# A change to a kernel

A Trainium2 kernel in raw Bass. Each change is traced through the code before it is run; then its result is given, and at the end why.

## The inputs

From the reference program:

~~~python
D_MODEL = 1024
BATCH = 1
SEQ = 1024
DEPTH = 2
CHUNK = 64
N_META = 16
Q_BLOCK = 128
A_HEADS = 4
A_DH = 64
A_DV = 2 * A_DH
A_QK = A_HEADS * 2 * A_DH
A_W = A_HEADS * A_DV
B_HEADS = 8
B_DH = 64
B_W = B_HEADS * B_DH
EVEN_W = A_W + B_W
EVEN_SPLITS = (A_QK, A_QK, A_W, A_W, B_W, B_W, B_W, B_W)
EVEN_IN = 2 * A_QK + 2 * A_W + 4 * B_W
C_HEADS = 8
C_NOPE = 128
C_ROPE = 64
C_DV = 128
C_QK = C_NOPE + C_ROPE
Q_LORA = 512
KV_LORA = 256
C_W = C_HEADS * C_DV
ODD_SPLITS = (Q_LORA, KV_LORA, C_ROPE, C_W)
ODD_IN = Q_LORA + KV_LORA + C_ROPE + C_W
ROPE_THETA = 10000.0
LN_EPS = 1e-5
RMS_EPS = 1e-6
ALPHA = (2.0 * DEPTH) ** 0.25
BETA = (8.0 * DEPTH) ** -0.25
N_EVEN = (DEPTH + 1) // 2
N_ODD = DEPTH // 2
kernel_name = "hybrid_diff_stickbreak_mla_streaming"
_drawn_inputs = setup_inputs
def setup_inputs(seed: int = 0) -> dict:
    key = jax.random.key(seed)
    k = jax.random.split(key, 18)
    n = jax.random.normal
    f32 = jnp.float32
    return {
        "x": n(k[0], (BATCH, SEQ, D_MODEL), f32),
        "meta": n(k[1], (N_META, D_MODEL), f32),
        "ln_g": 1.0 + 0.02 * n(k[2], (DEPTH, D_MODEL), f32),
        "ln_b": 0.02 * n(k[3], (DEPTH, D_MODEL), f32),
        "ev_w_in": n(k[4], (N_EVEN, D_MODEL, EVEN_IN), f32) * D_MODEL ** -0.5,
        "ev_w_out": n(k[5], (N_EVEN, EVEN_W, D_MODEL), f32) * (EVEN_W ** -0.5 * BETA),
        "ev_lam_q1": 0.1 * n(k[6], (N_EVEN, A_DH), f32),
        "ev_lam_k1": 0.1 * n(k[7], (N_EVEN, A_DH), f32),
        "ev_lam_q2": 0.1 * n(k[8], (N_EVEN, A_DH), f32),
        "ev_lam_k2": 0.1 * n(k[9], (N_EVEN, A_DH), f32),
        "ev_subln": 1.0 + 0.02 * n(k[10], (N_EVEN, A_DV), f32),
        "od_w_in": n(k[11], (N_ODD, D_MODEL, ODD_IN), f32) * D_MODEL ** -0.5,
        "od_q_norm": 1.0 + 0.02 * n(k[12], (N_ODD, Q_LORA), f32),
        "od_w_uq": n(k[13], (N_ODD, Q_LORA, C_HEADS * C_QK), f32) * Q_LORA ** -0.5,
        "od_kv_norm": 1.0 + 0.02 * n(k[14], (N_ODD, KV_LORA), f32),
        "od_w_ukv": n(k[15], (N_ODD, KV_LORA, C_HEADS * (C_NOPE + C_DV)), f32) * KV_LORA ** -0.5,
        "od_w_out": n(k[16], (N_ODD, C_W, D_MODEL), f32) * (C_W ** -0.5 * BETA),
    }
def setup_inputs(seed=0):
    import zlib
    import numpy as np
    out = dict(_drawn_inputs(seed))
    spreads = {}
    factors = {'meta': 4.227,
     'ev_lam_q1': 64.0,
     'ev_lam_k1': 6.28,
     'ev_lam_q2': 4.479,
     'ev_lam_k2': 8.0,
     'ev_subln': 8.0,
     'od_q_norm': 8.0,
     'od_w_uq': 2.98,
     'od_kv_norm': 8.0}
    for name, (base, spread) in spreads.items():
        noise = np.random.default_rng([zlib.crc32(name.encode()), seed]).standard_normal(out[name].shape)
        drawn = base * np.exp(spread * noise) if base else spread * noise
        out[name] = jnp.asarray(drawn.astype(out[name].dtype))
    for name, factor in factors.items():
        out[name] = (out[name] * factor).astype(out[name].dtype)
    return out
~~~

## The kernel

This version passes the check below. Parts that the changes do not touch are left out, as marked.

~~~python
import concourse.bass as bass
from concourse import mybir
from collections import namedtuple
from contextlib import ExitStack
import math
import numpy as np
F32 = mybir.dt.float32
F32R = mybir.dt.float32r
BF16 = mybir.dt.bfloat16
ALU = mybir.AluOpType
ACT = mybir.ActivationFunctionType
AX_X = mybir.AxisListType.X
META, SEQ, D = 16, 1024, 1024
TOK = META + SEQ
KD = D // 128
CHUNK = 64
CHUNKS = [(0, 352), (352, 344), (696, 344)]
# ... lines 18 to 20 left out
A_UNITS, B_UNITS, HEADS = 4, 4, 8
UNITS = A_UNITS + B_UNITS
# ... lines 23 to 30 left out
QL_T, KVL_T = 4, 2
# ... lines 32 to 48 left out
def proj_cols(s):
    c0, w = CHUNKS[s[3]]
    return (META, w - META) if s[1] in ("g1", "qn", "qr") and s[3] == 0 else (c0, w)
# ... lines 52 to 64 left out
NO_HI = ("v0", "vn", "cq", "ckv")
# ... lines 66 to 83 left out
GROUPS, TSTEPS = make_groups()
# ... lines 85 to 92 left out
def chunk_of(i):
    q0, _ = query_cols(i)
    return next(c for c, (c0, w) in enumerate(CHUNKS) if q0 + 128 <= c0 + w)
# ... lines 96 to 98 left out
def queries(u, chunks):
    qn = proj("qn", u)[chunks]
# ... lines 101 to 142 left out
BEFORE, WITHIN = [before_attention(n) for n in range(2)], [in_attention(n) for n in range(2)]
PROJ = [s for s in BEFORE[0] + WITHIN[0] + BEFORE[1] + WITHIN[1] if s[0] == "P"]
TILES = [[s[1:3] for s in BEFORE[n] + WITHIN[n] if s[0] == "P" and s[1] != "rms0" and s[3] == 0] for n in range(2)]
O_STEPS = [("O", 0, b) for b in [META_Q] + list(range(NB))] + [("O", 1, b) for b in range(NB)]
# ... lines 147 to 149 left out
STATIONARY = WEIGHTS
# ... lines 151 to 158 left out
class Lines:
# ... lines 160 to 165 left out
    def put(self, engine, line, step, ns, after=(), tail=0, table=None):
        self.lines.setdefault((engine, line), []).append((step, ns, [k for k in after if k], tail, table))
# ... lines 168 to 177 left out
    def run(self):
        while True:
# ... lines 180 to 196 left out
            step, ns, _, tail, table = self.lines[engine, line].pop(0)
# ... lines 198 to 211 left out
def weave(layer):
    L = Lines(len(TURN_BANKS[layer]), "exp" if layer else None)
# ... lines 214 to 220 left out
        c0, w = CHUNKS[c]
# ... lines 222 to 231 left out
    def evacuated(s):
        return ("dve", s) if s in within else None
    for n, s in enumerate(s_steps):
        _, t, m, c = s
        g, i, slot = TSTEPS[t]
        _, kind, u, head, _ = GROUPS[g]
        chunks = score_chunks(i)
        w = chunks[c][1]
        after = [freed(s_steps[n - len(banks)])] if n >= len(banks) else []
        if m == 0 and c == 0 and head == 0:
            cq = chunk_of(i)
# ... lines 243 to 272 left out
    for g in groups:
        _, kind, u, head, blocks = GROUPS[g]
        turns = turns_of(blocks)
        for k, tiles in enumerate(turns):
# ... lines 277 to 287 left out
            step = ("T", g, k)
# ... lines 289 to 325 left out
        kind, u = WEIGHTS[n]
# ... lines 327 to 331 left out
            stored = [("sp", ("Y", unit_groups(layer, UNITS - 2)[-1]))]
# ... lines 333 to 341 left out
    for at, k in enumerate(WO_ORDER[layer]):
        gone = ("pe", within[-1]) if layer == 0 or k < QL_T else ("pe", ("P", "vn", HEADS - 1, 2)) if k < QL_T + KVL_T else None
        pre_x = unit_groups(0, UNITS - 2)[-1]
        pre_x = ("pe", ("X", pre_x, len(turns_of(GROUPS[pre_x][4])) - 1))
        if layer == 0 and k < EARLY_WO:
            gone = last_score(UNITS - 2, 2) if k < 2 else pre_x
        if layer and k >= QL_T + KVL_T:
            gone = last_score(HEADS - 4, 2)
        y_in = ("sp", ("LW", n0 + 1)) if layer and k < QL_T else None
# ... lines 351 to 357 left out
    if layer == 0:
        for k in range(3):
            v = ("VT", 0, 0, k)
            L.put("pe", "V", v, 330, [], 170)
# ... lines 362 to 367 stand in the diff
        before = [read(within[turn[s] - 2])] if turn[s] >= 2 else []
        ready = []
        end = []
        if kind == "rms0":
            L.put("pe", "p", s, 4 * pe_ns(w), before + [("act", ("SQ", u))], 170)
        else:
# ... lines 374 to 377 left out
            if kind in ("q0", "qn", "qr") and u >= 1:
                end = [last_score(u - 1, c)]
            if kind in ("v0", "vn") and u >= 1:
                end = [("pe", ("VT", layer, u - 1, 2))]
            steps = 3 * KT_OF[kind]
            for j in range(steps):
                L.put("pe", "p", s if j == steps - 1 else (*s, j), pe_ns(w),
                      (before + ready if j == 0 else []) + (end if j == steps - 1 else []), 170)
        a, d = {"k0": (700, 870), "q0": (700, 870), "g0": (360, 440), "g1": (360, 440), "rms0": (0, 580),
                "kn": (360, 440), "qn": (360, 440), "qr": (1450, 2700)}.get(kind, (0, 440))
        if kind not in NO_HI:
            wait = []
            if kind == "g0" and c == 0 and u >= 1:
                wait = [("dve", ("P", "rms0", u - 1, 2)) if u - 1 < A_UNITS else ("pool", ("Y", unit_groups(0, u - 1)[-1]))]
            if kind == "qr":
                older = [r for r in within[:turn[s]] if r[1] == "qr"]
                wait = [evacuated(older[-1])] if older else []
            table = {"g0": "exp" if u < A_UNITS else "sigmoid", "rms0": "log"}.get(kind)
            if kind == "rms0":
                L.put("act", "P", ("R", *s), 460, [("pe", s)], 100, "log")
                if c == 2:
                    L.put("act", "P", s, 950, [("act", ("R", *s))], 100, "exp")
# ... lines 400 to 409 stand in the diff
            old = unit_groups(layer, u - 2)[-1] if u >= 2 else None
# ... lines 411 to 420 left out
    o_ready = [("pool", ("V", WEIGHT_AT["y", O_AT[first_o]])), evacuated(within[-1])]
    split = [(WO_OWNER[layer][k], ("WO", layer, k)) for k in OUT_TILES[layer]]
    for n, o in enumerate(FILLS[layer]):
# ... lines 424 to 429 left out
        if layer:
            L.put("sp", "O", o, 200, [last_score(HEADS - 2, 2), ("pool", ("V", n0))], 5000)
# ... lines 432 to 449 left out
    for layer in range(2):
# ... lines 451 to 469 left out
ORDER = make_orders()
assert max(n for n, s in enumerate(ORDER["dve"]) if s[0] == "S" and kind_of(s[1]) == "A") < \
    ORDER["dve"].index(("C", FIRST_B))
WO_AT = {(n, k): [s for s in ORDER[WO_OWNER[n][k]] if s[0] == "WO"].index(("WO", n, k)) + 1
         for n in range(2) for k in range(KD)}
PTURN = {s: n for n, s in enumerate(PROJ)}
N_CONSTS = 6
SLOT = {s: n % 2 for n, s in enumerate(STATIONARY)}
TURN_BEFORE, TURN_BANK = {}, {}
_bank_turns = {}
for _s in PROJ:
    TURN_BANK[_s] = PTURN[_s] % 2
    TURN_BEFORE[_s] = _bank_turns.get(TURN_BANK[_s])
    _bank_turns[TURN_BANK[_s]] = PTURN[_s]
# ... lines 484 to 489 left out
Q_COPY = count_before(PROJ, lambda s: s[1] in ("q0", "qr"))
# ... lines 491 to 497 stand in the diff
    if _s[0] == "S":
# ... lines 499 to 503 left out
for _s in ORDER["act"]:
# ... lines 505 to 509 left out
for _s in ORDER["pe"]:
# ... lines 511 to 539 left out
GATED = {g: n + 1 for n, g in enumerate(g for g in B_GROUPS if GROUPS[g][3] == 1)}
# ... lines 541 to 544 left out
STORES = [s for s in ORDER["sp"] if s[0] in ("F", "Y")]
STORE_AT = {s: n for n, s in enumerate(STORES)}
LAT_SUMS = [(kind, c, j) for kind, c in LAT_NORMS for j in range(LAT_TILES[kind])]
LAT_SQ_AT = {s: n for n, s in enumerate(LAT_SUMS)}
# ... lines 549 to 554 stand in the diff
                 qnorm, kvnorm, dist, masks, rope, out):
    yd = nc.dram_tensor("y_scratch", (2, UNITS, 128, TOK), F32, kind="Internal").ap()
    gd = nc.dram_tensor("gate_scratch", (HEADS, 128, TOK), F32, kind="Internal").ap()
    hd = nc.dram_tensor("h1_scratch", (SEQ, D), F32, kind="Internal").ap()
    ctx = ExitStack()
    with ctx:
# ... lines 561 to 628 left out
        kpe = sb("kpe", [128, TOK], F32R, st)
        rtmp = sb("rtmp", [128, 2, 352], F32, st)
        kpe2 = sb("kpe2", [128, TOK], F32R, st)
        lsq = rtmp
# ... lines 633 to 642 left out
        lat = {"ncq": (0, QL_T, 1), "nckv": (QL_T, KVL_T, 1 + QL_T)}
# ... lines 644 to 647 left out
        def weights_of(layer, rows, g, slot, a, b):
            if layer == 0:
                return pb[rows, g % 2, slot, a:b]
# ... lines 651 to 657 stand in the diff
            y_done y_half y_evac ln_stats ln_root h_ready h_half h_last h_stored_0 h_stored_1
            act_step dve_step pool_step""".split()
        S = {n: sem(n) for n in names}
        def raw_out(layer, k):
            return pre[k // 2][:, k % 2, :] if layer == 0 and k < EARLY_WO else woraw[:, 1, k, 0:D]
        def lat_bank(kind, c):
            return bank[(2 if kind == "ncq" else 5) + c]
# ... lines 665 to 699 left out
        LAST0 = last_turn("g0", UNITS - 1)
        LAST1 = last_turn("qn", HEADS - 1)
# ... lines 702 to 707 left out
        def _(sp):
# ... lines 709 to 725 left out
            def out_weight(layer, k):
                if layer == 0 and k == 0:
                    sp.wait_ge(S["s_done"], S_CHUNK[GROUP_STEPS[unit_groups(0, UNITS - 2)[-1]][-1], 0, 2] + 1)
# ... lines 729 to 733 left out
                if layer and k == QL_T:
                    sp.wait_ge(S["proj_done"], last_turn("vn", HEADS - 1) + 1)
                if k == (0 if layer else EARLY_WO):
                    sp.wait_ge(S["proj_done"], (LAST1 if layer else LAST0) + 1)
# ... lines 738 to 740 left out
            for n, (k0, kn, c0, w) in enumerate(X_PIECES):
# ... lines 742 to 750 left out
            for s in ORDER["sp"]:
# ... lines 752 to 755 left out
                if s[0] == "P":
                    if s == ("P", "cq", 0, 0):
                        sp.wait_ge(S["tr_lo"], T_TURN[("O", 0, NB - 1), 1] + 1)
# ... lines 759 to 765 stand in the diff
                        u = s[1]
                        sp.wait_ge(S["unit_done"], u + 1)
# ... lines 768 to 777 left out
                if s[0] == "L":
                    if s[1] == 0:
                        all_arrived(sp, "g_stored", HEADS)
                    else:
                        sp.wait_ge(S["o_evac"], unit_groups(1, s[1] - 1)[-1] + 1)
                    sp.dma_start(gate1[:, META:TOK], gd[s[1], :, META:TOK]).then_inc(S["g_loaded"], 16)
# ... lines 784 to 790 stand in the diff
                    sp.dma_start(g_, lng[layer:layer + 1, :].to_broadcast([128, D])).then_inc(S["lnp_in"], 16)
                    sp.dma_start(b_, lnb[layer:layer + 1, :].to_broadcast([128, D])).then_inc(S["lnp_in"], 16)
                if s[0] == "O":
# ... lines 794 to 801 left out
                    elif layer:
                        sp.wait_ge(S["s_done"], S_CHUNK[GROUP_STEPS[unit_groups(1, HEADS - 2)[-1]][-1], 0, 2] + 1)
# ... lines 804 to 811 left out
        def _(pool):
            step = [0]
# ... lines 814 to 827 left out
            def split_weights(upto):
                while split_[0] <= min(upto, len(WEIGHTS) - 1):
# ... lines 830 to 833 left out
                    if i >= 2:
                        before = STATIONARY[i - 2]
                        if before[0] == "y":
                            pool.wait_ge(S["y_done"], before[1] + 1)
                        else:
                            pool.wait_ge(S["proj_done"], last_turn(*before) + 1)
# ... lines 840 to 865 left out
            def clear_meta_values(layer):
                if layer == 0:
                    pool.wait_ge(S["x_split"], len(X_PIECES))
                else:
                    pool.wait_ge(S["proj_done"], last_turn("g1", HEADS - 1) + 1)
# ... lines 871 to 901 left out
            def copy_queries(s):
# ... lines 903 to 909 stand in the diff
                        to, from_ = qst[64:128, m, :, cc], qst[0:64, m, :, cc]
                    elif m == 0:
                        to, from_ = qpe[64:128, m, 0, cc], qpe[0:64, m, 0, cc]
                    else:
                        to, from_ = qpe[0:64, m, 0, cc], qpe[64:128, m, 0, cc]
# ... lines 915 to 917 left out
                ins.then_inc(S["q_copied"], 1)
                pool.wait_ge(S["q_copied"], Q_COPY[s])
            def hide_keys():
# ... lines 921 to 926 left out
                    ins = nc.gpsimd.tensor_scalar(to[:, :, half, :], one_row, MASKED * half, 1.0, ALU.mult, ALU.mult)
# ... lines 928 to 934 stand in the diff
                if u > A_UNITS + 1:
# ... lines 936 to 946 left out
            def gate_group(g):
# ... lines 948 to 954 stand in the diff
                gated[0] = GATED[g]
# ... lines 956 to 961 left out
            for s in ORDER["pool"]:
                if s == ("P", "v0", 0, 0):
                    clear_meta_values(0)
                if s == ("P", "kpe", 0, 0):
                    hide_keys()
                if s[0] == "W":
                    split_weights(s[1])
                    if s[1] == WEIGHT_AT["qn", 0]:
                        clear_meta_values(1)
                if s[0] == "P" and s[1] in ("q0", "qr"):
                    copy_queries(s)
                if s[0] == "LM" and s[3] == LAT_TILES[s[1]] - 2:
                    (t0, nt, _), (c0, w) = lat[s[1]], CHUNKS[s[2]]
                    tiles, cc = slice(t0, t0 + nt), slice(c0, c0 + w)
                    pool.wait_ge(S["lat_norm"], LAT_NORM_AT[s[1:3]] + 1)
                    split(big[:, 0, tiles, cc], big[:, 1, tiles, cc], lraw[:, tiles, cc]).then_inc(S["lat_split"], 1)
# ... lines 978 to 1018 left out
        def v_parts(s, part):
# ... lines 1020 to 1024 left out
            cuts = [(slice(0, META), 0, 1), (slice(0, 128), 1, 3)] if k == 0 else [(slice(0, 128), 0, 3)]
# ... lines 1026 to 1031 left out
        def _(act):
            A = nc.scalar.activation
            def split_x():
                for n, (k0, kn, c0, w) in enumerate(X_PIECES):
                    if n == len(X_PIECES) - 2:
                        evacuate(PROJ[0])
                    act.wait_ge(S[f"x_in_{n}"], 16)
                    ks = slice(k0, k0 + kn)
                    A(big[:, 0, ks, c0:c0 + w], xin[:, ks, c0:c0 + w], ACT.Copy).then_inc(S["x_hi"], 1)
            def square(kind, c, j):
# ... lines 1042 to 1049 stand in the diff
                    act.wait_ge(S["lat_add"], LAT_ADD_AT[before, c_, LAT_TILES[before] - 1] + 1)
                if g and j == 1:
                    act.wait_ge(S["lat_sum"], g)
                if j > 1:
                    act.wait_ge(S["lat_add"], LAT_ADD_AT[kind, c, j - 1] + 1)
                A(lsq[:, (g + min(j, 1)) % 2, 0:w], lraw[:, t0 + j, c0:c0 + w], ACT.Square).then_inc(S["lat_sq"], 1)
            def root(kind, c):
                src = lat_bank(kind, c)[:, 0:CHUNKS[c][1]]
                act.wait_ge(S["lat_sum"], LAT_NORM_AT[kind, c] + 1)
                A(src, src, ACT.Sqrt, bias=eps[:, 0:1], scale=1.0 / (128 * lat[kind][1])).then_inc(S["lat_root"], 1)
            def evacuate(s):
                _, kind, u, c = s
                if kind in NO_HI + ("rms0",):
                    return
                turn = PTURN[s]
                c0, w = proj_cols(s)
                cc = slice(c0, c0 + w)
                src = bank[TURN_BANK[s]]
                act.wait_ge(S["proj_done"], turn + 1)
                if kind == "k0":
                    for m in range(2):
                        ins = A(kst[0:64, u % 2, m, cc], src[64 * m:64 * m + 64, 0:w], ACT.Copy)
                elif kind == "q0":
                    for m in range(2):
                        ins = A(qst[0:64, m, 0, cc], src[64 * m:64 * m + 64, 0:w], ACT.Copy, scale=q_scale(u))
# ... lines 1075 to 1081 stand in the diff
                        ins = A(gate[:, cc], src[:, 0:w], ACT.Tanh, scale=0.5)
                    else:
                        ins = A(gate[:, cc], src[:, 0:w], ACT.Sigmoid)
                elif kind == "g1":
                    if c == 0 and u >= 2:
                        arrived(act, "g_stored", u - 2)
# ... lines 1088 to 1097 stand in the diff
                elif kind == "kn":
                    ins = A(kh[:, u % 2, 0, cc], src[:, 0:w], ACT.Copy)
                elif kind == "qn":
                    ins = A(qh[:, 0, cc], src[:, 0:w], ACT.Copy)
                ins.then_inc(S["proj_hi"], 1)
            def mean_log(s):
                _, _, u, c = s
                c0, w = CHUNKS[c]
                act.wait_ge(S["proj_done"], PTURN[s] + 1)
                A(sq[:, c0:c0 + w], bank[TURN_BANK[s]][:, 0:w], ACT.Ln, bias=eps[:, 0:1], scale=1.0 / 128)\
                    .then_inc(S["rms_log"], 1)
            def inverse_root(u):
                act.wait_ge(S["rms_log"], len(CHUNKS) * (u + 1))
                A(sq[:, :], sq[:, :], ACT.Exp, scale=-0.5).then_inc(S["rms_inverse"], 1)
            def out_weight(layer, k):
                act.wait_ge(S[f"wo_in_{k}"], 16 * (layer + 1))
                if layer == 0 and k == 0:
                    act.wait_ge(S["proj_done"], LAST0 + 1)
# ... lines 1116 to 1160 left out
            def turned_weights(g, k):
                R = bufs(GROUPS[g][0])["ring"]
# ... lines 1163 to 1167 left out
                A(R[0:rows, r % NRING, 0, 0:w], bank[T_BANK[t]][0:rows, 0:w], ACT.Copy).then_inc(S["tr_hi"], 1)
# ... lines 1169 to 1255 left out
        def _(dve):
            V = nc.vector
            step = [0]
            def then(ins):
                step[0] += 1
                ins.then_inc(S["dve_step"], 1)
                dve.wait_ge(S["dve_step"], step[0])
            def constants():
                dve.wait_ge(S["consts"], 16 * N_CONSTS)
                for j in range(2):
                    then(V.tensor_tensor_reduce(out=lamv[:, 2 * j, :], in0=lamv[:, 2 * j, :], in1=lamv[:, 2 * j + 1, :],
                                                scale=1.0, scalar=0.0, op0=ALU.mult, op1=ALU.add,
                                                accum_out=small[:, 62 + j:63 + j]))
                then(V.tensor_scalar(rmsg[:, 0:1], rmsg[:, 0:1], 0.5 * (1.0 - LAM_INIT), None, ALU.mult))
                V.tensor_scalar(rmsg[:, 7:8], rmsg[:, 0:1], 0.0, None, ALU.mult).then_inc(S["lam_exp"], 1)
            def negative_lambda():
                dve.wait_ge(S["act_step"], 1)
                then(V.tensor_tensor(small[:, 58:59], small[:, 61:62], small[:, 60:61], ALU.subtract))
                then(V.tensor_scalar(small[:, 59:60], small[:, 58:59], -LAM_INIT, None, ALU.add))
            def split_x():
                for n, (k0, kn, c0, w) in enumerate(X_PIECES):
                    if n == len(X_PIECES) - 2:
                        evacuate(PROJ[0])
                    dve.wait_ge(S["x_hi"], n + 1)
                    ks = slice(k0, k0 + kn)
                    V.tensor_tensor(big[:, 1, ks, c0:c0 + w], xin[:, ks, c0:c0 + w], lo_hi(big[:, 0, ks, c0:c0 + w]),
                                    ALU.subtract).then_inc(S["x_split"], 1)
            def rotate(s, cc, w):
                src = bank[TURN_BANK[s]][:, 0:w]
# ... lines 1285 to 1291 stand in the diff
                c0, w = proj_cols(s)
                cc = slice(c0, c0 + w)
# ... lines 1294 to 1300 stand in the diff
                        ins = V.tensor_tensor(kst[64:128, u % 2, m, cc], src[64 * m:64 * m + 64, 0:w],
                                              lo_hi(kst[0:64, u % 2, m, cc]), ALU.subtract)
                elif kind == "q0":
                    for m in range(2):
                        ins = V.scalar_tensor_tensor(
                            out=qst[0:64, m, 1, cc], in0=src[64 * m:64 * m + 64, 0:w],
                            scalar=q_scale(u), in1=lo_hi(qst[0:64, m, 0, cc]), op0=ALU.mult, op1=ALU.subtract)
                elif kind in ("v0", "vn"):
                    ins = V.tensor_copy((vt1 if kind == "vn" else vt)[:, cc], src[:, 0:w])
                elif kind == "g0" and u < A_UNITS:
                    ins = V.scalar_tensor_tensor(out=gate[:, cc], in0=gate[:, cc], scalar=1.0, in1=src[:, 0:w],
                                                 op0=ALU.add, op1=ALU.mult)
                elif kind == "g0":
                    ins = V.tensor_tensor(gate[:, cc], src[:, 0:w], gate[:, cc], ALU.mult)
# ... lines 1315 to 1321 stand in the diff
                    if (kind, u, c) == ("cq", 1, 0):
                        all_arrived(dve, "h_stored", NB)
# ... lines 1324 to 1334 stand in the diff
                    then(last)
                    for h in range(2):
                        rows = slice(64 * h, 64 * h + 64)
                        ins = V.tensor_tensor(qpe[0:64, h, 1, cc], rtmp[rows, 1, 0:w], lo_hi(qpe[rows, h, 0, cc]),
                                              ALU.subtract)
                elif kind == "kn":
                    ins = V.tensor_tensor(kh[:, u % 2, 1, cc], src[:, 0:w], lo_hi(kh[:, u % 2, 0, cc]), ALU.subtract)
# ... lines 1342 to 1347 stand in the diff
                if j > 1:
                    dve.wait_ge(S["lat_add"], LAT_ADD_AT[kind, c, j - 1] + 1)
                V.tensor_tensor(lsq[:, g % 2, 0:w], lsq[:, g % 2, 0:w], lsq[:, (g + 1) % 2, 0:w], ALU.add)\
                    .then_inc(S["lat_add"], 1)
            def invert_root(kind, c):
                src = lat_bank(kind, c)[:, 0:CHUNKS[c][1]]
                dve.wait_ge(S["lat_root"], LAT_NORM_AT[kind, c] + 1)
                step[0] += 1
                V.reciprocal(src, src).then_inc(S["dve_step"], 1)
            def normalise(kind, c, k):
                t0, nt, _ = lat[kind]
                c0, w = CHUNKS[c]
                dve.wait_ge(S["dve_step"], step[0])
# ... lines 1361 to 1364 left out
                if k == nt - 2:
                    ins.then_inc(S["lat_norm"], 1)
# ... lines 1367 to 1371 left out
            def scores(t, m, c):
# ... lines 1373 to 1385 left out
                if kind == "A":
# ... lines 1387 to 1389 left out
                    V.tensor_tensor_reduce(out=tb[0:rows, t % 2, m, c0:c0 + w], in0=src,
                                           in1=distt[0:rows, d0 + c0:d0 + c0 + w], scale=1.0, scalar=-3.0e38,
                                           op0=ALU.add, op1=ALU.max, accum_out=mx).then_inc(S["s_free_dve"], 1)
# ... lines 1393 to 1395 left out
            def maxima(t, m):
# ... lines 1397 to 1405 left out
                else:
                    dve.wait_ge(S["dve_step"], step[0])
# ... lines 1408 to 1415 left out
            def weights(t):
# ... lines 1417 to 1421 left out
                P = weights_of(layer, slice(0, rows), g, slot, 0, n)
# ... lines 1423 to 1425 left out
                if kind == "A":
# ... lines 1427 to 1430 left out
                    V.scalar_tensor_tensor(out=P[:, 0:n], in0=tb[0:rows, t % 2, 1, 0:n], scalar=st_(14, 15), in1=P[:, 0:n],
                                           op0=ALU.mult, op1=ALU.add).then_inc(S["p_ready_dve"], 1)
# ... lines 1433 to 1447 left out
            def turned_weights(g, k):
                R = bufs(GROUPS[g][0])["ring"]
# ... lines 1450 to 1452 left out
                V.tensor_tensor(R[0:rows, r % NRING, 1, 0:w], bank[T_BANK[t]][0:rows, 0:w],
                                lo_hi(R[0:rows, r % NRING, 0, 0:w]), ALU.subtract).then_inc(S["tr_lo"], 1)
            def output(g):
# ... lines 1456 to 1467 left out
                if kind == "B":
                    n = STORE_AT["Y", g - 9 - head] + 2 if u == UNITS - 1 else STORE_AT["Y", g + 1 - head]
# ... lines 1470 to 1472 left out
                    rows = slice(DH * head, DH * head + DH)
                    dve.wait_ge(S["o_tmp"], B_GROUPS.index(g) + 1)
                    for i in blocks:
                        q0, rows_ = query_cols(i)
                        at = slice(q0 - c0, q0 - c0 + (META if i == META_Q else 128))
                        last = 0 if i == META_Q else i + 1
                        ins = V.scalar_tensor_tensor(out=O[rows, c0 + at.start:c0 + at.stop], in0=PO[0:64, at],
                                                     scalar=vlast[:, u % 2, head, last:last + 1], in1=otmp[:, at],
                                                     op0=ALU.add, op1=ALU.add)
# ... lines 1482 to 1486 left out
            def out_weight(layer, k):
                dve.wait_ge(S["wo_hi"], KD * layer + WO_ORDER[layer].index(k) + 1)
                V.tensor_tensor(wok[:, 1, k, :], raw_out(layer, k), lo_hi(wok[:, 0, k, :]), ALU.subtract)\
# ... lines 1490 to 1496 stand in the diff
                _, layer, b = s
# ... lines 1498 to 1506 left out
                if n - (NB + 1) * layer >= 2:
                    before = O_STEPS[n - 2]
                    if before[2] != META_Q:
                        arrived(dve, "h_stored", NB * layer + before[2])
                    if layer == 0:
                        dve.wait_ge(S["tr_done"], T_TURN[before, 1] + 1)
                def add_half(half):
                    hs = slice(512 * half, 512 * half + 512)
                    return V.scalar_tensor_tensor(out=rs[0:rows, n % 2, hs], in0=xr[0:rows, n % 2, hs], scalar=ALPHA,
                                                  in1=out_bank(n, half)[0:rows, :], op0=ALU.mult, op1=ALU.add)
# ... lines 1517 to 1532 left out
            def norm_block(s):
# ... lines 1534 to 1540 left out
                then(V.scalar_tensor_tensor(out=rs[0:rows, n % 2, :], in0=rs[0:rows, n % 2, :],
# ... lines 1542 to 1544 left out
                then(V.reciprocal(small[0:rows, o + 15:o + 16], small[0:rows, o + 14:o + 15]))
                cuts = (0, D // 2, D) if n == 2 * NB else (0, D)
                for a, b in zip(cuts, cuts[1:]):
                    V.scalar_tensor_tensor(out=rs[0:rows, n % 2, a:b], in0=rs[0:rows, n % 2, a:b],
                                           scalar=small[0:rows, o + 15:o + 16], in1=lg[0:rows, 1, a:b],
                                           op0=ALU.mult, op1=ALU.add).then_inc(S["h_ready" if b == D else "h_half"], 1)
# ... lines 1551 to 1557 left out
                                    bank[T_BANK[t]][:, :].rearrange("p (j c) -> p j c", j=4)[:, :, 0:w],
                                    lo_hi(h1t[:, 0, 4 * k:4 * k + 4, c0:c0 + w]), ALU.subtract).then_inc(S["tr_lo"], 1)
# ... lines 1560 to 1565 stand in the diff
                        constants()
                    if s == ("P", "v0", 0, 0):
# ... lines 1568 to 1601 left out
        def _(pe):
# ... lines 1603 to 1607 left out
            def bank_free(s):
                if TURN_BEFORE[s] is not None:
                    before = PROJ[TURN_BEFORE[s]]
                    if before[1] == "rms0":
                        pe.wait_ge(S["rms_log"], RMS_COUNT[before])
# ... lines 1613 to 1619 stand in the diff
                kt = KT_OF[kind]
                c0, w = proj_cols(s)
# ... lines 1622 to 1624 left out
                if kind == "cq" and u == 0:
                    pe.wait_ge(S["tr_lo"], T_TURN[("O", 0, (c0 + w - 1 - META) // 128), 1] + 1)
                bank_free(s)
                if (kind, u, c) == ("cq", 0, 0):
                    pe.wait_ge(S["y_evac"], NB - 1)
                if (kind, u, c) == ("kn", 0, 0):
                    pe.wait_ge(S["lat_split"], 2 * len(CHUNKS))
                dst = bank[TURN_BANK[s]][:, 0:w]
                for k in range(kt):
                    if turn < len(CHUNKS) and (k, c0) in X_FIRST:
                        pe.wait_ge(S["x_split"], X_FIRST[k, c0] + 1)
                    for a, b in ((0, 0), (0, 1), (1, 0)):
# ... lines 1637 to 1639 left out
                        if last:
                            ins.then_inc(S["proj_done"], 1)
                        else:
                            yield
            def norm_sum(s):
                _, kind, u, c = s
                c0, w = CHUNKS[c]
                bank_free(s)
                pe.wait_ge(S["sq_done"], u + 1)
                mm(bank[TURN_BANK[s]][:, 0:w], ones[:, :], sq[:, c0:c0 + w], start=True, stop=True)\
                    .then_inc(S["proj_done"], 1)
            def latent_sum(kind, c):
                w = CHUNKS[c][1]
                pe.wait_ge(S["lat_add"], LAT_ADD_AT[kind, c, LAT_TILES[kind] - 1] + 1)
                mm(lat_bank(kind, c)[:, 0:w], ones[:, :], lsq[:, LAT_NORM_AT[kind, c] % 2, 0:w], start=True, stop=True)\
                    .then_inc(S["lat_sum"], 1)
            def turn_v(s):
# ... lines 1657 to 1659 left out
                    pe.wait_ge(S["consts"], 16 * N_CONSTS)
                if layer == 0 and u >= A_UNITS:
# ... lines 1662 to 1668 stand in the diff
                    pe.wait_ge(S["tr_lo"], T_BEFORE[t] + 1)
                for j, tile in enumerate(V_TILES[k]):
# ... lines 1671 to 1673 left out
            def scores(t, m, c):
# ... lines 1675 to 1677 left out
                chunks = score_chunks(i)
                c0, w = chunks[c]
# ... lines 1680 to 1686 stand in the diff
                    pe.wait_ge(S["s_free_" + S_OWNER[S_BEFORE[b]]], S_FREED[S_BEFORE[b]])
                dst = bank[S_BANK[b]][:, 0:w]
                qc = slice(q0, q0 + 128)
                if kind == "C":
# ... lines 1691 to 1693 left out
                    prods += [(qpe[:, u % 2, a, qc], (kpe, kpe2)[a][:, c0:c0 + w]) for a in (0, 1)]
# ... lines 1695 to 1697 left out
                for k, (l, r) in enumerate(prods):
                    ins = mm(dst, l, r, start=(k == 0), stop=(k == len(prods) - 1))
                ins.then_inc(S["s_done"], 1)
            def turn_weights(g, k):
                layer, kind, u, head, blocks = GROUPS[g]
                t = T_TURN[g, k]
                if k == 0:
                    for slot, t_ in enumerate(GROUP_STEPS[g]):
# ... lines 1706 to 1721 left out
            def product(g, k):
# ... lines 1723 to 1732 left out
                for part in (0, 1):
# ... lines 1734 to 1736 left out
                    for tile in turns[k]:
# ... lines 1738 to 1745 left out
                        for j, l in enumerate(prods):
# ... lines 1747 to 1751 left out
            def out_block(s):
                _, layer, b = s[:3]
                n = O_AT[s[:3]]
                pe.wait_ge(S["w_ready"], WEIGHT_AT["y", n] + 1)
# ... lines 1756 to 1762 stand in the diff
                        pe.wait_ge(S["s_free_" + S_OWNER[x_]], S_FREED[x_])
                tiles = OUT_TILES[layer]
# ... lines 1765 to 1780 left out
            def turn_h(s):
# ... lines 1782 to 1785 left out
                if b == META_Q:
                    pe.wait_ge(S["y_gated"], GATED[unit_groups(0, UNITS - 1)[-1]])
# ... lines 1788 to 1891 left out
~~~

## The check

Each version is built for the chip and then run in the instruction-level simulator with its race detector on. The run must end, and the outputs must be finite and agree with the reference within bounds. A version can fail by a data race, a semaphore race, a deadlock, NaN or inf, wrong values, a read of memory that it has not written, or a refusal by the build. The simulator fills memory that was never written with NaN and refuses most reads of bytes that still belong to an earlier tile. The race detector takes semaphore waits and drains, with what follows from them, as order. Queue order serves between TensorE's matmuls and transposes, except in the row-tile case below; on another engine it does not order a compute instruction's write after an earlier compute instruction's read, whatever the distance. It also counts as data races, when nothing orders them, two engines on one PSUM bank and 32-partition quadrant, reads included; two matmuls from different row tiles of one tiling mode into one bank and quadrant; and two Pool instructions in which different Q7 cores both read or both write the same 16 partitions, the cores being counted from each operand's start partition. A wait on an engine's compute instruction covers its earlier compute instructions. Most reads of SBUF or PSUM bytes last written under another tensor's name are refused, padding included.

## Change 1, to the kernel above

~~~diff
--- before.py
+++ after.py
@@ -362,6 +362,7 @@
             L.put_turned(v, ("act", "T", v, 430, [("pe", v)], 100), ("dve", "T", v, 480, [("act", v)], 90))
     first_o = O_STEPS[layer * (NB + 1)]
     turn = {s: n for n, s in enumerate(within)}
+    held = []
     for s in within:
         _, kind, u, c = s
         c0, w = CHUNKS[c]
@@ -400,10 +401,15 @@
             else:
                 L.put("act", "P", s, a, [("pe", s)] + wait, 100, table)
         if kind == "qr":
-            L.put("dve", "P", ("R", *s), 450, [("act", s)], 90)
-            d -= 450
-        L.put("dve", "P", s, d, [("pe" if kind in NO_HI + ("rms0",) else "act", s),
-                                 evacuated(("P", "g0", u, c)) if kind == "rms0" else None], 90)
+            L.put("dve", "P", ("R", *s), 1450, [("act", s)], 90)
+            d -= 1450
+        wait = [("pe" if kind in NO_HI + ("rms0",) else "act", s),
+                                 evacuated(("P", "g0", u, c)) if kind == "rms0" else None]
+        held = [(s, d, wait)] + held
+        if kind != "qr":
+            for step in held:
+                L.put("dve", "P", *step, 90)
+            held = []
         if kind in ("q0", "qr"):
             L.put("pool", "Q", s, 1400 if kind == "q0" else 900, [("dve", s)], 70)
         if kind in ("v0", "vn") and c == 2:
@@ -491,7 +497,6 @@
 ROTATED = count_before(PROJ, lambda s: s[1] in ("kpe", "qr"))
 HI_COUNT = count_before(PROJ, lambda s: s[1] not in NO_HI + ("rms0",))
 RMS_COUNT = count_before(PROJ, lambda s: s[1] == "rms0")
-ROTATES = [PTURN[s] for s in PROJ if s[1] in ("kpe", "qr")]
 S_CHUNK = {}
 S_OWNER = []
 for _s in ORDER["pe"]:
@@ -549,6 +554,9 @@
 LAT_ADD_AT = {s: n for n, s in enumerate(s for s in LAT_SUMS if s[2])}
 def q_scale(u):
     return SCALE64 / SLOPES[u] if u < A_UNITS else 1.0
+EVAC_AT = {s: n + 1 for n, s in enumerate(s for s in ORDER["dve"] if s[0] == "P")}
+def last_evac(kind, u):
+    return EVAC_AT["P", kind, u, len(CHUNKS) - 1]
 def last_turn(kind, u):
     return PTURN[("P", kind, u, len(CHUNKS) - 1)]
 def trunk_kernel(nc, ht, x, meta, w0, wo0, w1, wuq_n, wuq_r, wukv, wo1, lng, lnb, lam, subln,
@@ -651,7 +659,7 @@
             return pb1[rows, g % 2, PB_COLS[0] * slot + a:PB_COLS[0] * slot + b]
         names = """consts const_pool x_in_0 x_in_1 x_in_2 x_in_3 x_in_4 x_in_5 x_in_6 x_in_7 x_hi x_split
             w_raw_0 w_raw_1 w_ready y_split wo_hi wo_split_pool wo_split_dve
-            wo_in_0 wo_in_1 wo_in_2 wo_in_3 wo_in_4 wo_in_5 wo_in_6 wo_in_7 proj_done proj_hi proj_evac proj_read rms_log rms_inverse q_copied lat_sq lat_add lat_sum lat_root lat_norm lat_split
+            wo_in_0 wo_in_1 wo_in_2 wo_in_3 wo_in_4 wo_in_5 wo_in_6 wo_in_7 proj_done proj_hi proj_evac proj_read rotated rms_log rms_inverse q_copied lat_sq lat_add lat_sum lat_root lat_norm lat_split
             s_done s_free_dve s_free_act max_ready exp_done inverted v_cleared v_stepped y_gated p_ready_dve p_ready_pool
             tr_done tr_hi tr_lo pv_done o_tmp o_evac sq_done unit_done y_stored_0 y_stored_1
             g_stored_0 g_stored_1 g_loaded lam_exp rope_in hide_rows lnp_in res_in_0 res_in_1
@@ -759,7 +767,7 @@
                         all_arrived(sp, "h_stored", NB)
                         sp.dma_start(ropet[:, :, :], rope).then_inc(S["rope_in"], 16)
                     if s[1] == "g1" and s[3] == len(CHUNKS) - 1:
-                        sp.wait_ge(S["proj_evac"], PTURN[s] + 1)
+                        sp.wait_ge(S["proj_evac"], EVAC_AT[s])
                         sp.dma_start(gd[s[2], :, META:TOK], gtmp[:, s[2] % 2, META:TOK]).then_inc(slot("g_stored", s[2]), 16)
                 if s in STORE_AT:
                     if s[0] == "F":
@@ -784,7 +792,7 @@
                 if s[0] == "O" and O_AT[s] in (0, NB + 1):
                     layer = s[1]
                     if layer:
-                        sp.wait_ge(S["proj_evac"], PTURN["P", "qr", HEADS - 2, 2] + 1)
+                        sp.wait_ge(S["proj_evac"], EVAC_AT["P", "qr", HEADS - 2, 2])
                     else:
                         sp.wait_ge(S["p_ready_dve"], P_COUNT[FIRST_C - 1])
                     g_, b_ = (lngb1 if layer else lngb)[:, 0, :], (lngb1 if layer else lngb)[:, 1, :]
@@ -903,7 +911,7 @@
                 _, kind, u, c = s
                 c0, w = proj_cols(s)
                 cc = slice(c0, c0 + w)
-                pool.wait_ge(S["proj_evac"], PTURN[s] + 1)
+                pool.wait_ge(S["proj_evac"], EVAC_AT[s])
                 settled()
                 for m in range(2):
                     if kind == "q0":
@@ -928,7 +936,7 @@
                 ins.then_inc(S["hide_rows"], 1)
                 pool.wait_ge(S["hide_rows"], 1)
             def step_values(u):
-                pool.wait_ge(S["proj_evac"], last_turn("v0", u) + 1)
+                pool.wait_ge(S["proj_evac"], last_evac("v0", u))
                 if u < A_UNITS + 2:
                     pool.wait_ge(S["unit_done"], u - 1)
                 pool.wait_ge(S["tr_done"], T_TURN["VT", 0, u - 1, 2] + 1)
@@ -948,7 +956,7 @@
                 _, _, u, _, blocks = GROUPS[g]
                 c0, w = group_cols(g)
                 for i in blocks:
-                    pool.wait_ge(S["proj_evac"], PTURN["P", "g0", u, chunk_of(i)] + 1)
+                    pool.wait_ge(S["proj_evac"], EVAC_AT["P", "g0", u, chunk_of(i)])
                 pool.wait_ge(S["o_evac"], g + 1)
                 nc.gpsimd.tensor_tensor(ot[:, c0:c0 + w], ot[:, c0:c0 + w], gate[:, c0:c0 + w], ALU.mult)\
                     .then_inc(S["y_gated"], 1)
@@ -1042,8 +1050,8 @@
                 t0, nt, _ = lat[kind]
                 c0, w = CHUNKS[c]
                 if c == 0 and j == 0:
-                    act.wait_ge(S["proj_evac"], last_turn(*(("cq", QL_T - 1) if kind == "ncq" else ("ckv", KVL_T - 1))) + 1)
-                    act.wait_ge(S["proj_evac"], last_turn("kpe", 0) + 1)
+                    act.wait_ge(S["proj_evac"], last_evac(*(("cq", QL_T - 1) if kind == "ncq" else ("ckv", KVL_T - 1))))
+                    act.wait_ge(S["proj_evac"], last_evac("kpe", 0))
                 g = LAT_NORM_AT[kind, c]
                 if g and j == 0:
                     before, c_ = LAT_NORMS[g - 1]
@@ -1075,7 +1083,7 @@
                 elif kind == "g0":
                     if c == 0 and u >= 1:
                         if u - 1 < A_UNITS:
-                            act.wait_ge(S["proj_evac"], last_turn("rms0", u - 1) + 1)
+                            act.wait_ge(S["proj_evac"], last_evac("rms0", u - 1))
                         else:
                             act.wait_ge(S["y_gated"], GATED[unit_groups(0, u - 1)[-1]])
                     if u < A_UNITS:
@@ -1088,10 +1096,10 @@
                     ins = A(gtmp[:, u % 2, cc], src[:, 0:w], ACT.Sigmoid)
                 elif kind in ("kpe", "qr"):
                     if s == ("P", "qr", 0, 0):
-                        act.wait_ge(S["proj_evac"], turn)
+                        act.wait_ge(S["proj_evac"], EVAC_AT[PROJ[turn - 1]])
                         act.wait_ge(S["lat_sum"], len(LAT_NORMS))
                     elif ROTATED[s] > 1:
-                        act.wait_ge(S["proj_evac"], ROTATES[ROTATED[s] - 2] + 1)
+                        act.wait_ge(S["rotated"], ROTATED[s] - 1)
                     for z in range(4):
                         a = 32 * (z ^ 1)
                         ins = A(rtmp[32 * z:32 * z + 32, 0, 0:w], src[a:a + 32, 0:w], ACT.Copy)
@@ -1285,7 +1293,7 @@
                 dve.wait_ge(S["rope_in"], 16)
                 V.tensor_tensor(rtmp[:, 1, 0:w], src, ropet[:, 0, cc], ALU.mult).then_inc(S["proj_read"], 1)
                 then(V.tensor_tensor(rtmp[:, 0, 0:w], rtmp[:, 0, 0:w], ropet[:, 1, cc], ALU.mult))
-                then(V.tensor_tensor(rtmp[:, 1, 0:w], rtmp[:, 0, 0:w], rtmp[:, 1, 0:w], ALU.add))
+                V.tensor_tensor(rtmp[:, 1, 0:w], rtmp[:, 0, 0:w], rtmp[:, 1, 0:w], ALU.add).then_inc(S["rotated"], 1)
             def evacuate(s):
                 _, kind, u, c = s
                 turn = PTURN[s]
@@ -1294,7 +1302,7 @@
                 src = bank[TURN_BANK[s]]
                 if kind in NO_HI + ("rms0",):
                     dve.wait_ge(S["proj_done"], turn + 1)
-                else:
+                elif kind != "qr":
                     dve.wait_ge(S["proj_hi"], HI_COUNT[s])
                 if kind == "k0":
                     for m in range(2):
@@ -1315,7 +1323,7 @@
                 elif kind == "g1":
                     ins = V.tensor_tensor(gtmp[:, u % 2, cc], src[:, 0:w], gtmp[:, u % 2, cc], ALU.mult)
                 elif kind == "rms0":
-                    dve.wait_ge(S["proj_evac"], PTURN["P", "g0", u, c] + 1)
+                    dve.wait_ge(S["proj_evac"], EVAC_AT["P", "g0", u, c])
                     ins = V.scalar_tensor_tensor(out=ot[:, cc], in0=ot[:, cc], scalar=rmsg[:, 0:1], in1=gate[:, cc],
                                                  op0=ALU.mult, op1=ALU.mult)
                 elif kind in ("cq", "ckv"):
@@ -1324,11 +1332,12 @@
                     ins = V.tensor_copy(lraw[:, u + (QL_T if kind == "ckv" else 0), cc], src[:, 0:w])
                 elif kind == "kpe":
                     rotate(s, cc, w)
+                    dve.wait_ge(S["rotated"], ROTATED[s])
                     then(V.tensor_copy(kpe[:, cc], rtmp[:, 1, 0:w]))
                     then(V.tensor_copy(kpe2[0:64, cc], rtmp[0:64, 1, 0:w]))
                     ins = V.tensor_tensor(kpe[64:128, cc], rtmp[64:128, 1, 0:w], lo_hi(kpe[64:128, cc]), ALU.subtract)
                 elif kind == "qr":
-                    rotate(s, cc, w)
+                    dve.wait_ge(S["rotated"], ROTATED[s])
                     for h in range(2):
                         rows = slice(64 * h, 64 * h + 64)
                         last = V.tensor_copy(qpe[rows, h, 0, cc], rtmp[rows, 1, 0:w])
@@ -1342,6 +1351,10 @@
                 elif kind == "qn":
                     ins = V.tensor_tensor(qh[:, 1, cc], src[:, 0:w], lo_hi(qh[:, 0, cc]), ALU.subtract)
                 ins.then_inc(S["proj_evac"], 1)
+            def rotate_queries(s):
+                c0, w = proj_cols(s)
+                dve.wait_ge(S["proj_hi"], HI_COUNT[s])
+                rotate(s, slice(c0, c0 + w), w)
             def add_square(kind, c, j):
                 g, w = LAT_NORM_AT[kind, c], CHUNKS[c][1]
                 dve.wait_ge(S["lat_sq"], LAT_SQ_AT[kind, c, j] + 1)
@@ -1490,7 +1503,7 @@
                     .then_inc(S["wo_split_dve"], 1)
             def gated(s):
                 u = s[1]
-                dve.wait_ge(S["proj_evac"], last_turn("rms0", u) + 1)
+                dve.wait_ge(S["proj_evac"], last_evac("rms0", u))
                 dve.wait_ge(S["rms_inverse"], u + 1)
                 V.tensor_tensor(ot[:, :], ot[:, :], sq[:, :], ALU.mult).then_inc(S["unit_done"], 1)
             def add_block(s):
@@ -1560,6 +1573,8 @@
             split_x()
             last = None
             for s in ORDER["dve"]:
+                if s[0] == "R":
+                    rotate_queries(s[1:])
                 if s[0] == "P" and s != PROJ[0]:
                     evacuate(s)
                     if s == ("P", "k0", 0, 1):
@@ -1613,7 +1628,7 @@
                     elif before[1] in ("kpe", "qr"):
                         pe.wait_ge(S["proj_read"], ROTATED[before])
                     else:
-                        pe.wait_ge(S["proj_evac"], TURN_BEFORE[s] + 1)
+                        pe.wait_ge(S["proj_evac"], EVAC_AT[before])
             def project(s):
                 _, kind, u, c = s
                 turn = PTURN[s]
@@ -1662,7 +1677,7 @@
                     pe.wait_ge(S["v_stepped"], u - A_UNITS + 1)
                     v = sq
                 else:
-                    pe.wait_ge(S["proj_evac"], last_turn("vn" if layer else "v0", u) + 1)
+                    pe.wait_ge(S["proj_evac"], last_evac("vn" if layer else "v0", u))
                     v = bufs(layer)["vt"]
                 t = T_TURN[s]
                 if T_BEFORE[t] is not None:
@@ -1680,7 +1695,7 @@
                 if m == 0 and c == 0 and head == 0:
                     cq = chunk_of(i)
                     if layer:
-                        pe.wait_ge(S["proj_evac"], PTURN["P", "qn", u, cq] + 1)
+                        pe.wait_ge(S["proj_evac"], EVAC_AT["P", "qn", u, cq])
                     pe.wait_ge(S["q_copied"], Q_COPY["P", "qr" if layer else "q0", u - u % 2 if layer else u, cq])
                 b = S_CHUNK[t, m, c]
                 if S_BEFORE[b] is not None:
@@ -1756,7 +1771,7 @@
                 if n > (NB + 1) * layer + 1:
                     pe.wait_ge(S["y_evac"], n - 1)
                 elif n in (0, NB + 1):
-                    pe.wait_ge(S["proj_evac"], (LAST1 if layer else LAST0) + 1)
+                    pe.wait_ge(S["proj_evac"], last_evac("qn", HEADS - 1) if layer else last_evac("g0", UNITS - 1))
                 else:
                     for b_ in (-1, -2, -3):
                         x_ = len(S_OWNER) + b_ if layer else S_CHUNK[FIRST_C, 0, 0] + b_
~~~

### Trace

1. The diff in order.
- `weave`: adds `held`; a qr's DVE P step goes behind the next non-qr P step, and R gets 1450 ns.
- `ROTATES` goes; `EVAC_AT` and `last_evac` come, counted in `ORDER["dve"]`.
- New semaphore `rotated`.
- SP (`g1` store, LN parameters), Pool (`copy_queries`, `step_values`, `gate_group`), ACT (`square`, `g0`): `proj_evac` thresholds move from `PTURN` to `EVAC_AT`.
- ACT kpe/qr, except the first qr, which keeps its `proj_evac` wait: the wait before writing `rtmp[:, 0]` becomes `rotated >= ROTATED[s] - 1`.
- `rotate`: the last add increments `rotated` and no longer waits through `then`.
- `evacuate`: qr skips `proj_hi` and `rotate`; kpe and qr wait on `rotated`; rms0 uses `EVAC_AT`.
- New `rotate_queries`, called on R steps; `gated` and the PE waits use `EVAC_AT`.

2. Do the new thresholds count correctly? Each `evacuate` ends in `ins.then_inc(S["proj_evac"], 1)`. The loop skips only `PROJ[0]`, which `split_x` evacuates instead. The k-th P step in DVE order therefore brings the count to k, and `EVAC_AT` is n + 1 over that order. This relies on `PROJ[0]` being the first P step, as `split_x` makes it in execution. Thresholds for kpe, g0, rms0, qn and qr name the right instruction. `last_evac("kpe", 0)` looks up `("P","kpe",0,2)`, a valid key.

3. Can `rotated` be met by the wrong increment? Only the third instruction of `rotate` increments it, on DVE alone. Rotations follow PROJ order: three kpe, then the qr steps. kpe chunks 0, 1, 2 have `ROTATED` 1, 2, 3; ACT waits 0 (skipped), 1, 2, and DVE waits 1, 2, 3. The count is monotone with one writer engine, so the semaphore itself is sound.

4. Is the read after write inside a rotation closed? `then` covers the product into `rtmp[:, 0]`, and with it the earlier write of `rtmp[:, 1]`. The add writes `rtmp[:, 1]`. Both kpe and qr wait for `rotated >= ROTATED[s]` before their copies. Closed by that line.

5. Is ACT's write of `rtmp[:, 0]` for the next rotation ordered? The last reader of `rtmp[:, 0]` is the add that increments `rotated`. ACT waits for it in `act.wait_ge(S["rotated"], ROTATED[s] - 1)`. Half 0 is safe.

6. Half 1 has later readers: does anything order them before the next rotation's write? For kpe chunk 0 the DVE stream is:
- `rotate`, then `wait rotated >= 1`;
- `then(V.tensor_copy(kpe...))` and `then(V.tensor_copy(kpe2...))`, both waited on;
- `ins = V.tensor_tensor(kpe[64:128, cc], rtmp[64:128, 1, 0:w], ...)`, which increments `proj_evac` with no wait behind it.
The next rotation opens with `V.tensor_tensor(rtmp[:, 1, 0:w], src, ropet[:, 0, cc], ALU.mult)`. It writes partitions 0-127, columns 0:344, of half 1. The subtract reads partitions 64-127, columns 0:352. The bytes overlap: this is a write after a read on DVE, which queue order does not close under the check.

7. Which waits stand between them for kpe chunk 1? DVE waits `proj_hi` at `HI_COUNT[s]`, then `rope_in >= 16`, satisfied since chunk 0. The `proj_hi` wait leads to ACT's kpe chunk 1. ACT waited `proj_done` and `rotated >= 1`. `rotated` 1 belongs to the add, which is earlier than the subtract, so it does not cover the subtract. Before the change ACT waited `proj_evac >= ROTATES[0] + 1`, the subtract's own increment, and DVE inherited that through `proj_hi`. That edge is gone.

8. Could PE supply it through `proj_done`? If the kpe chunks have turns n, n+1, n+2, then `bank_free` for n+1 looks at turn n-1, evacuated before chunk 0. It does not cover chunk 0's subtract. For n+2 it looks at chunk 0, where the kpe branch waits `proj_read >= ROTATED[before]`. `proj_read` is on the first instruction of the rotation, earlier still. With one other tile alternating between the kpe chunks, kpe chunk 1 would share chunk 0's bank and again get only `proj_read`.

9. Are the kpe chunks that close? The order function is left out. Stationary weights have two slots, and Pool refills slot i after `last_turn(*before)` of tile i-2, the last chunk of that tile. All chunks of a tile must run before the tile two later can be loaded. At most neighbouring tiles can mix, so a fully chunk-major order with seven tiles per chunk is impossible.

10. Could another DVE step between them wait past the subtract? `add_square` follows ACT's `square`, whose first instance waits `last_evac("kpe", 0)`, so the latent sums come after all three chunks. The layer-0 output blocks use `then`, but `cq` tile 0 needs the last turned block before its last chunk, and kpe appears to come after it. Layer-1 attention comes later. The printed lines show no covering wait between chunk 0's subtract and chunk 1's multiply. The left-out middle of the DVE loop cannot be read.

11. The qr path has the same hole. `evacuate` of qr ends with two subtracts reading `rtmp[rows, 1, 0:w]`; only the copies were waited on. The next `rotate_queries` writes half 1 after `proj_hi`, whose ACT side waited only on the previous `rotated`. Attention steps between might order it by chance. The scheduler's `wait = [evacuated(older[-1])]` shapes issue order and emits no semaphore wait.

12. Does `held` lose or reverse steps? Two qr steps in a row would come out reversed, and a trailing qr would be dropped. `LAST1` is qn of the last head and qr exists for even heads, so a trailing qr is unlikely. Adjacent qr steps cannot be settled, since the list is left out. The new DVE R branch serves qr only; if qr 0 lay outside `within`, its R step might be missing and DVE would hang. `u >= 1` in the qn/qr `end` test suggests unit 0 is inside `within`.

13. Does PE reuse of a projection bank hold? The only PSUM read by `rotate` carries `proj_read`, and ACT's reads of the bank precede it through `proj_hi`. That closes the bank for qr and kpe.

14. Ranking: the kpe chunk 0 to chunk 1 write after read on `rtmp[:, 1]` needs no special timing and is reached before any qr. The qr instance and the schedule hazards come later. DVE would probably still compute correct numbers, but the race detector should report two unordered accesses. The forecast is a data race in SBUF.

Verdict before the run: it fails with a data race (chance of passing: 9 in 100).

### Result

The version failed with a data race.

~~~text
RaceCondition: Single-core race (core 0)
WRITE(rtmp) without proper synchronization with prior op READ(rtmp) which is DVE instruction #1175, but this WRITE is only synchronized with DVE instructions through #1174.
Prior Instruction I-6370 : DVE TensorTensor wait:S[dve_step]>=108 out=[dt.float32r@kpe_set+66560:[[1040, 64], [1, 352]]] in=[dt.float32@rtmp_set+45408:[[704, 64], [1, 352]], dt.float32@kpe_set+66560:[[1040, 64], [1, 352]]] op=AluOpType.subtract  update:S[proj_evac]++1
Current Instruction I-6375 : DVE TensorTensor wait:S[rope_in]>=16 out=[dt.float32@rtmp_set+352:[[704, 128], [1, 344]]] in=[dt.float32@bank0_set:[[512, 128], [1, 344]], dt.float32@ropet_set+352:[[2080, 128], [1, 344]]] op=AluOpType.mult  update:S[proj_read]++1
~~~

## Trying a fix

Step 6 found this fault: READ I-6370, DVE #1175, is kpe chunk 0's final subtract, incrementing `proj_evac`; WRITE I-6375 is chunk 1's first multiply into `rtmp[:, 1]`, ordered only through #1174. Waiting for that increment after each kpe or qr evacuation also cures step 11's instance.

~~~diff
--- before.py
+++ after.py
@@ -1352,4 +1352,6 @@
                     ins = V.tensor_tensor(qh[:, 1, cc], src[:, 0:w], lo_hi(qh[:, 0, cc]), ALU.subtract)
                 ins.then_inc(S["proj_evac"], 1)
+                if kind in ("kpe", "qr"):
+                    dve.wait_ge(S["proj_evac"], EVAC_AT[s])
             def rotate_queries(s):
                 c0, w = proj_cols(s)
~~~

The next rotation's multiply now follows a wait that counts the last subtract and, with it, the earlier reads of `rtmp[:, 1]`. The awaited increment is DVE's own and already issued, so no new deadlock arises. The count rests on `PROJ[0]` being first in DVE order. Remaining risks are adjacent qr steps being reversed by `held`, and some left-out layer-1 access that relied on ACT's former `proj_evac` wait. Chance of passing: 80 in 100.

The patched version passed the check.

The pass confirms that DVE's wait on its own `proj_evac` increment cures the race; the patched version was not run on a chip. The change stays whole. The wait sits behind every kpe and qr evacuation, so it also holds back DVE steps that touch no `rtmp`, and that overlap is given up. `rotate`, just before its first multiply, could wait for the previous rotation's `EVAC_AT` instead. No run tested the qr waits alone.

## Why change 1 failed

The deciding rule is the check's: on VectorE, queue order does not put a write after an earlier read. Before the change, ACT waited for `ROTATES[ROTATED[s] - 2] + 1` on `proj_evac`, and VectorE inherited that through `proj_hi`.

No version was run on a chip. By the model of held instructions on the Trainium skill's Vector engine page, an instruction whose SBUF output starts in another quadrant than the last SBUF output starts only when all earlier Vector instructions have finished. The subtract's output starts at partition 64 and the multiply's at partition 0, so the multiply, or an instruction between the two, is held. By that model a chip would not meet this race. The added wait gives the same order explicitly, without resting on the model, and the check requires such a wait.

The trace in hindsight. The forecast was right. Steps 6 and 7 decided it, and both hold. Steps 8 to 10 rested partly on left-out order lines; the result settles that nothing between the two instructions covered the read. Step 11's qr hazard is the same missing wait. No run names that pair, and the patched version covers it, since its new wait follows the evacuation of qr as well as kpe. Step 12's doubts about reversed or dropped qr steps rested on unseen lists. The patched version keeps `held` unchanged and passes, so the check found no harm from them on this order.

To carry over. When a wait on a buffer's last reader is replaced by one on an earlier instruction so that work can start sooner, list every later reader of every half of that buffer, and check what still orders the next write after each, including on the same VectorE queue and through other engines' waits.
